# A change to a kernel

A Trainium2 kernel in raw Bass for eight cores. Each change is traced through the code before it is run; then its result is given, and at the end why.

## The inputs

From the reference program:

~~~python
D_MODEL = 1024
BATCH = 16
SEQ = 2048
DEPTH = 2
HEAD_DIM = 64
ROPE_THETA = 10000.0
BLOCK = 128
NORM_EPS = 1e-6
NEG_INF = -1e30
DA_HEADS = D_MODEL // (2 * HEAD_DIM)
DA_QK = DA_HEADS * 2 * HEAD_DIM
DA_V = DA_HEADS * 2 * HEAD_DIM
WINDOW = 128
SW_HEADS = D_MODEL // HEAD_DIM
SW_KV_HEADS = 4
SW_GROUP = SW_HEADS // SW_KV_HEADS
FFN_HIDDEN = ((8 * D_MODEL // 3 + 255) // 256) * 256
N_A = DEPTH // 2
N_B = DEPTH - N_A
def setup_inputs(seed: int = 0) -> dict:
    key = jax.random.key(seed)
    ks = jax.random.split(key, 24)
    f32 = jnp.float32
    def w(k, shape, fan_in):
        return jax.random.normal(k, shape, f32) * (fan_in ** -0.5)
    def gain(k, shape):
        return 1.0 + 0.02 * jax.random.normal(k, shape, f32)
    x = jax.random.normal(ks[0], (BATCH, SEQ, D_MODEL), f32)
    offset = jax.random.randint(ks[1], (BATCH, 1), 0, 4096, dtype=jnp.int32)
    positions = jnp.arange(SEQ, dtype=jnp.int32)[None, :] + offset
    return {
        'x': x,
        'positions': positions,
        'attn_norm': gain(ks[2], (DEPTH, D_MODEL)),
        'ffn_norm': gain(ks[3], (DEPTH, D_MODEL)),
        'w_gate_up': w(ks[4], (DEPTH, D_MODEL, 2 * FFN_HIDDEN), D_MODEL),
        'w_down': w(ks[5], (DEPTH, FFN_HIDDEN, D_MODEL), FFN_HIDDEN),
        'da_w_qkv': w(ks[6], (N_A, D_MODEL, 2 * DA_QK + DA_V), D_MODEL),
        'da_q_norm': gain(ks[7], (N_A, 2, HEAD_DIM)),
        'da_k_norm': gain(ks[8], (N_A, 2, HEAD_DIM)),
        'da_lambda': 0.1 * jax.random.normal(ks[9], (N_A, 4, HEAD_DIM), f32),
        'da_subln': gain(ks[10], (N_A, 2 * HEAD_DIM)),
        'da_w_o': w(ks[11], (N_A, DA_V, D_MODEL), DA_V),
        'kv_norm': gain(ks[12], (D_MODEL,)),
        'w_kv': w(ks[13], (D_MODEL, 2 * SW_KV_HEADS * HEAD_DIM), D_MODEL),
        'k_norm': gain(ks[14], (HEAD_DIM,)),
        'sw_w_q': w(ks[15], (N_B, D_MODEL, SW_HEADS * HEAD_DIM), D_MODEL),
        'sw_q_norm': gain(ks[16], (N_B, HEAD_DIM)),
        'sw_sinks': 0.5 * jax.random.normal(ks[17], (N_B, SW_HEADS), f32),
        'sw_w_o': w(ks[18], (N_B, SW_HEADS * HEAD_DIM, D_MODEL), SW_HEADS * HEAD_DIM),
    }
~~~

## The kernel

This version passes the check below. Parts that the changes do not touch are left out, as marked.

~~~python
import math
from contextlib import ExitStack
import numpy as np
import concourse.bass as bass
import concourse.mybir as mybir
from concourse.bass_utils import run_bass_kernel_spmd
F32 = mybir.dt.float32
BF16 = mybir.dt.bfloat16
I32 = mybir.dt.int32
ALU = mybir.AluOpType
AF = mybir.ActivationFunctionType
AX = mybir.AxisListType
D = 1024
S_LEN = 2048
NSEQ = 2
T = 512
NST = 4
NMT = S_LEN // T
NT = NSEQ * NMT
HID = 2816
NHC = 22
NDN = 11
EPS = 1e-6
NRING = 5
NX = 12
NSTG = 4
LAMBDA_INIT = 0.8 - 0.6 * math.exp(-0.3 * 0)
P_AN0, P_AN1, P_FN0, P_FN1, P_KVN = 0, 8, 16, 24, 32
P_QN0, P_KN0, P_SUB, P_KN1, P_QN1 = 40, 41, 42, 43, 44
P_SINK = 45
P_LAM = 61
P_INVF = 61 + 256
NPC = P_INVF + 1
C_ID, C_MCUR, C_MPREV, C_BONES, C_OMEAN, C_RPERM = 0, 128, 256, 384, 512, 640
NCC = 768
SLABS = ["qk%d" % n for n in range(8)] + ["v0_%d_%d" % (hf, q) for hf in range(2) for q in range(2)]
# ... lines 37 to 39 left out
NSLAB = len(SLABS)
SLAB_ID = {s: i for i, s in enumerate(SLABS)}
def layers(s):
    return s < NT, s >= 1
def job_order(s):
    l0, l1 = layers(s)
    a = [(0, j) for j in range(16 if s == 0 else 8)] if l0 else []
    b = [(1, j) for j in range(10)] if l1 else []
    if l0 and l1:
        out = a[:4] + b[:5] + a[4:5] + b[5:8] + a[5:6] + b[8:] + a[6:]
    else:
        out = a + b
    return out, [(2, j) for j in range(8, 16)] if s + 1 < NT else []
NZ = [len(job_order(s)[0]) for s in range(NT + 1)]
JOBS = [job_order(s)[0] + job_order(s)[1] for s in range(NT + 1)]
JB = [sum(len(j) for j in JOBS[:s]) for s in range(NT + 2)]
def job_tile(s, k):
    return s + (0, -1, 1)[JOBS[s][k][0]]
def raw_banks():
    bank, before, held = [], [], {}
    for s in range(NT + 1):
        for k in range(len(JOBS[s])):
            n = JB[s] + k
            b = (0, 1, 2, 4)[n % 4] if k < NZ[s] else n % 2
            bank.append(b)
            before.append(held.get(b))
            held[b] = n
    return bank, before
RAW, RAW_BEFORE = raw_banks()
def n_values(s):
    l0, l1 = layers(s)
    return (4 if l1 else 0) + (8 if l0 else 0)
VB = [sum(n_values(q) for q in range(s)) for s in range(NT + 2)]
def swa_units(mt):
    units = []
    for st in range(NST):
        blks = [(st * 128, st, C_MPREV)] if 4 * mt + st > 0 else []
        blks.append((128 + st * 128, st + 1, C_MCUR))
        for g in range(2):
            for bi, blk in enumerate(blks):
                units.append((st, g, bi == 0, bi == len(blks) - 1) + blk)
    return units
def att_steps(u):
    return [(h, j) for h in range(8) for j in range(4 * (u % NMT) + 4)]
def prob_bases():
    bw, ba, n = [], [], 0
    for s in range(NT + 1):
        l0, l1 = layers(s)
        bw.append(n)
        n += len(swa_units((s - 1) % NMT)) if l1 else 0
        ba.append(n)
        n += len(att_steps(s)) if l0 else 0
    return bw, ba
PBW, PBA = prob_bases()
def norm_order():
    order = [(0, 0)]
    for s in range(NT + 1):
        l0, l1 = layers(s)
        order += [(3, s - 1)] if l1 else []
        if l0:
            order += [(1, s)] + ([(0, s + 1)] if s + 1 < NT else []) + [(2, s)]
    return {k: i for i, k in enumerate(order)}
def mask_counts():
    out, n = [], 0
    for s in range(NT + 1):
        l0, l1 = layers(s)
        for _ in swa_units((s - 1) % NMT) if l1 else []:
            n += 1
            out.append((n, True))
        for h, j in att_steps(s) if l0 else []:
            diag = j >= 4 * (s % NMT)
            n += int(diag)
            out.append((n, diag))
    return out
MASKED = mask_counts()
NORD = norm_order()
COST = {"raw": 0.87, "bon": 0.22, "rot": 0.22, "sS": 0.22, "sAV": 0.54, "S": 0.22, "AV": 0.54, "t1": 0.35, "t0": 0.35, "ss": 0.22,
        "wo1": 0.87, "g1": 0.87, "u1": 0.87, "wo0": 1.73, "dn1": 2.4, "dn0": 2.4, "nm": 0.7, "g0": 1.73, "u0": 1.73}
def cost(it):
    if it[0] == "gap":
        return it[1]
    if it[0] == "vv":
        return 0.87
    return COST.get(it[0], 0.0)
def weave(a, b):
    ta, tb = sum(map(cost, a)) or 1.0, sum(map(cost, b)) or 1.0
    out, i, j, ca, cb = [], 0, 0, 0.0, 0.0
    while i < len(a) or j < len(b):
        if j == len(b) or (i < len(a) and ca / ta <= cb / tb):
            ca += cost(a[i])
            out.append(a[i])
            i += 1
        else:
            cb += cost(b[j])
            out.append(b[j])
            j += 1
    return [it for it in out if it[0] != "gap"]
def norm_items(k, done_with_sums):
    return done_with_sums + [("rst", k)] + [("nm", k, c) for c in range(8)]
def z_items(s):
    l0, l1 = layers(s)
    n = NZ[s]
    vals = ([("vv", 0, st, 0) for st in range(NST)] if l1 else []) + ([("vv", 1, v, hf) for v in range(8) for hf in range(2)] if l0 else [])
    out = []
    chunks = [("nm", 2, c) for c in range(8)]
    if l1 and not l0:
        out += [("ss", 2, 7), ("rst", 2)] + chunks
    for k in range(n + 3):
        if k < n:
            out.append(("raw", k, 0))
        if 0 <= k - 1 < n:
            out.append(("bon", k - 1))
        if k < n:
            out.append(("raw", k, 1))
        if l0 and l1:
            if k == 0:
                out += [("ss", 2, 7), ("rst", 2)]
            if 1 <= k < 4:
                out += chunks[3 * k - 3:3 * k]
        if k >= n and vals:
            out.append(vals.pop(0))
        if 0 <= k - 3 < n:
            out.append(("rot", k - 3))
        if k >= n and vals:
            out.append(vals.pop(0))
    units = []
    if l1:
        nu = len(swa_units((s - 1) % NMT))
        for k in range(nu + 2):
            if k < nu:
                units.append(("sS", k))
            if 0 <= k - 1 < nu:
                units.append(("smk", k - 1))
            if k >= 2:
                units.append(("sAV", k - 2))
    return out + weave(units, vals) + ([("halo",)] if l1 else [])
def x_items(s):
    l0, l1 = layers(s)
    att, dense, up = [], [], []
    if l0:
        steps = att_steps(s)
        for k in range(len(steps) + 2):
            if k < len(steps):
                att.append(("S", k))
            if 0 <= k - 1 < len(steps) and steps[k - 1][1] >= 4 * (s % NMT):
                att.append(("mk", k - 1))
            if k >= 2:
                h, j = steps[k - 2]
                if j == 0 and h > 0:
                    att.append(("gap", 0.8))
                att.append(("AV", k - 2))
                if j == 1 and h % 2 == 0 and h > 0:
                    att.append(("tail", h // 2 - 1))
    if l1:
        dense += [("gap", 1.0)] + [("t1", st) for st in range(NST)]
        for o in range(8):
            dense.append(("wo1", o, 0))
            if o > 0:
                dense.append(("ss", 3, o - 1))
            dense += [("wo1", o, 1), ("sq", 3, o)]
        dense += norm_items(3, [("gap", 1.0), ("ss", 3, 7), ("gap", 2.0)])
        for i in range(NHC):
            up += [("g1", i, 0), ("g1", i, 1), ("u1", i, 0), ("u1", i, 1)]
    return weave(att, dense + up)
def y_items(s):
    l0, l1 = layers(s)
    nxt = s + 1 < NT
    a, b = [], []
    if l1:
        for o in range(8):
            b += [("dn1", o, 0), ("dn1", o, 1), ("xo", o)]
            if o < 4 and l0:
                b.append(("xr", 4 + o))
    if l0:
        if not l1:
            a += [("xr", 4 + o) for o in range(4)]
        a += [("gap", 6.0), ("tail", 3), ("gap", 5.0)] + [("t0", st) for st in range(NST)] + [("gap", 1.0)]
        for o in range(8):
            a.append(("wo0", o))
            if o > 0:
                a.append(("ss", 1, o - 1))
            a.append(("sq", 1, o))
        a += [("gap", 1.0)] + norm_items(1, [("ss", 1, 7)]) + [("gap", 1.0)]
        if nxt:
            a[a.index(("t0", 3)) + 1:a.index(("t0", 3)) + 1] = [("pos",)] + [("xs", c) for c in range(4)]
    out = weave(a, b)
    if not l0:
        return out
    early = []
    for i in range(NHC):
        early.append(("g0", i))
        if nxt:
            if i == 0:
                early += [("xl", c) for c in range(4)]
            if i < 6:
                early += [("tab", 3 * i + q) for q in range(3)]
            if 3 <= i < 7:
                early += [("sq", 0, 2 * (i - 3)), ("sq", 0, 2 * (i - 3) + 1)]
        early.append(("u0", i))
        if nxt:
            if 3 <= i < 7:
                early += [("ss", 0, 2 * (i - 3)), ("ss", 0, 2 * (i - 3) + 1)]
            if i == 6:
                early.append(("rst", 0))
            if 7 <= i < 11:
                early += [("nm", 0, 2 * (i - 7)), ("nm", 0, 2 * (i - 7) + 1)]
        if i == 10:
            out += early
            early = []
    late = early
    for o in range(8):
        late.append(("dn0", o, 0))
        if o > 0:
            late.append(("ss", 2, o - 1))
        late += [("dn0", o, 1), ("sq", 2, o)]
    keys = []
    for k in range(NZ[s], len(JOBS[s])):
        keys += [("raw", k, 0), ("raw", k, 1), ("gap", 1.5), ("bon", k), ("gap", 1.5), ("rot", k), ("gap", 1.5)]
    return out + weave(keys, late)
PROLOGUE = [("xl", c) for c in range(4)] + [("xs", c) for c in range(4)] + [("pos",)] + [("tab", k) for k in range(18)]
for _c in range(8):
    PROLOGUE += [("sq", 0, _c), ("ss", 0, _c)]
PROLOGUE += [("cast", 0), ("cast", 1), ("rst", 0)] + [("nm", 0, c) for c in range(8)] + [("cast", n) for n in range(2, NRING)]
ITEMS = [z_items(s) + x_items(s) + y_items(s) for s in range(NT + 1)]
def item_slabs(s, it):
    kind = it[0]
    if kind == "raw":
        l, j = JOBS[s][it[1]]
        if l == 1:
            return [(s, "k1" if j < 2 else "q1_%d" % ((j - 2) // 2))]
        return [(s + l // 2, "qk%d" % (j // 2))]
    if kind == "vv":
        return [(s, "v1" if it[1] == 0 else "v0_%d_%d" % (it[2] // 4, it[3]))]
    if kind in ("wo0", "wo1"):
        return [(s, "%s_%d" % (kind, it[1] // 2))]
    if kind in ("g0", "u0", "g1", "u1"):
        return [(s, "gu%s_%d" % (kind[1], it[1]))]
    if kind in ("dn0", "dn1"):
        b = it[1] * NHC + it[2] * 11
        return [(s, "%s_%d" % (kind, k)) for k in range(b // 16, (b + 10) // 16 + 1)]
    return []
def load_order():
    order = []
    for s in range(NT + 1):
        for it in ITEMS[s]:
            order += [k for k in item_slabs(s, it) if k not in order[-400:]]
    return order
LOADS = load_order()
LOAD_ID = {k: n for n, k in enumerate(LOADS)}
CASTS = [name for s, name in LOADS if s == (0 if name in SLABS[:SLAB_ID["k1"]] else 1)]
CAST_ID = {name: m for m, name in enumerate(CASTS)}
FIRST_L1 = SLAB_ID["k1"]
def is_cast(n):
    s, name = LOADS[n]
    return s == (0 if SLAB_ID[name] < FIRST_L1 else 1)
def cast_places():
    last = {}
    for s in range(2):
        for i, it in enumerate(ITEMS[s]):
            for k in item_slabs(s, it):
                last[LOAD_ID[k]] = (s, i)
    places, at = {}, (0, 0)
    for n in range(NRING, len(LOADS)):
        if is_cast(n):
            at = max(at, last[n - NRING])
            places.setdefault(at, []).append(n)
    return places
CAST_AT = cast_places()
SLAB_GAIN = {"k1": P_KVN, "v1": P_KVN}
SLAB_GAIN.update(("q1_%d" % n, P_AN1) for n in range(4))
def build_program():
    nc = bass.Bass("TRN2", target_bir_lowering=False)
    es = ExitStack()
    dr = {}
    dr["x"] = nc.dram_tensor("x", [NT, 128, 8, T], F32, kind="ExternalInput").ap()
    dr["pos"] = nc.dram_tensor("pos", [NSEQ, S_LEN], I32, kind="ExternalInput").ap()
    dr["w"] = nc.dram_tensor("w", [NSLAB, 128, 2048], F32, kind="ExternalInput").ap()
    dr["params"] = nc.dram_tensor("params", [128, NPC], F32, kind="ExternalInput").ap()
    dr["consts"] = nc.dram_tensor("consts", [128, NCC], F32, kind="ExternalInput").ap()
    out_d = nc.dram_tensor("out", [NT, 128, 8, T], F32, kind="ExternalOutput").ap()
    wscr = nc.dram_tensor("wscr", [NSLAB, 128, 2048], BF16).ap()
    def sb(name, shape, dt):
        return es.enter_context(nc.sbuf_tensor(name, shape, dt))
    def sem(name):
        return es.enter_context(nc.semaphore(name))
    KT0 = sb("KT0", [128, 8, S_LEN], BF16)
    V0 = sb("V0", [128, 16, 8, 130], BF16)
    xb = sb("xb", [128, NX, T], F32)
    hA = sb("hA", [128, 8, T], BF16)
    hB = sb("hB", [128, 8, T], BF16)
    hC = sb("hC", [128, 8, T], BF16)
    ob = sb("ob", [128, NST, D], BF16)
    hid = sb("hid", [128, NHC, T], BF16)
    K1T = sb("K1T", [128, 2, 640], BF16)
    V1 = sb("V1", [128, 5, 4, 66], BF16)
    ring = [sb("ring%d" % i, [128, 2048], BF16) for i in range(NRING)]
    PT = [sb("PT%d" % i, [128, 1024], BF16) for i in range(3)]
# ... lines 337 to 342 left out
    rj = [sb("rj", [128, T], F32), gate[1]]
    t1 = [sb("t1_%d" % i, [128, T], F32) for i in range(2)]
    t2 = [sb("t2_%d" % i, [128, T], F32) for i in range(2)]
    stage = ob[:].rearrange("p a b -> p (a b)").bitcast(F32).rearrange("p (c n) -> p c n", c=4)
    et = t1[0][:].rearrange("p (s e) -> p s e", s=4)
    eo = [b[:].rearrange("p (s e) -> p s e", s=4) for b in (t1[1], t2[0], t2[1])]
    sqn = [sb("sqn%d" % i, [128, T], BF16) for i in range(2)]
# ... lines 350 to 361 left out
    ps = es.enter_context(nc.psum_tensor("ps", [128, 8 * 512], F32))
    lamw = rn[:, 0:128].rearrange("p (a d) -> p a d", a=2)
    q1T = hid[:, 0:8, :]
# ... lines 365 to 374 left out
    p_ss, p_raw, p_bon, p_rot, p_v, p_sc, p_av = sem("p_ss"), sem("p_raw"), sem("p_bon"), sem("p_rot"), sem("p_v"), sem("p_sc"), sem("p_av")
# ... lines 376 to 382 left out
    a_v, a_p, a_oln, a_ors, a_par, a_cw = sem("a_v"), sem("a_p"), sem("a_oln"), sem("a_ors"), sem("a_par"), sem("a_cw")
# ... lines 384 to 393 left out
    def bank(b, c0=0, n=512):
        return ps[:, b * 512 + c0: b * 512 + c0 + n]
    def cc(off, n=128):
        return cbf[:, off:off + n]
    def slab_view(n, stride):
        return ring[n % NRING][:].rearrange("p (kc n) -> p kc n", n=stride)
    def xc(t, c):
        return xb[:, (8 * t + c) % NX, :]
    def x_loads(t, c):
        return sum(1 for q in range(t + 1) for k in range(8) if (8 * q + k) % NX == (8 * t + c) % NX)
    def x_ready(t, c):
        return x_in[(8 * t + c) % NX], 16 * x_loads(t, c)
    def x_free(t, c):
        n = x_loads(t, c) - 1
        return (x_out[(8 * t + c) % NX], 16 * n) if n else None
# ... lines 409 to 418 left out
        l1 = s >= 1
# ... lines 420 to 441 left out
    def rot_bank(s, k):
        return 5 + (JB[s] + k) % 2 if k < NZ[s] else 2
    def rope_done(n):
        return (d_rope, (n + 1) // 2), (g_rope, n // 2)
    def rope_row(s, k):
        l, j = JOBS[s][k]
        if l == 1:
            return K1T[:, j, 128:640] if j < 2 else q1T[:, j - 2, :]
        tok0 = (job_tile(s, k) % NMT) * T
        return hC[:, j, :] if j < 8 else KT0[:, j - 8, tok0:tok0 + T]
    def halo_count(t):
        return 2 * (t - t // NMT)
    def pe_program(pe):
        arrived = set()
        def weights(s, name):
            n = LOAD_ID[(s, name)]
            if n not in arrived:
                arrived.add(n)
                if is_cast(n):
                    pe.wait_ge(a_cw, CAST_ID[name] + 1)
                    pe.wait_ge(d_cw, CAST_ID[name] + 1)
                else:
                    pe.wait_ge(ring_in[n % NRING], in_value[n])
            return n
        def project(s, name, colo, act, b, kcs=range(8), h_in=None):
            sv = slab_view(weights(s, name), 256)
            for kc in kcs:
                if h_in:
                    pe.wait_ge(h_in[0], h_in[1] + kc + 1)
                mm = pe.matmul(bank(b), lhsT=sv[:, kc, colo:colo + 128], rhs=act[:, kc, :], start=(kc == 0), stop=(kc == 7))
            return mm
        def stats(t, k, c):
            n = 8 * NORD[(k, t)] + c
            pe.wait_ge(a_sq, n + 1)
            b = {0: 2, 1: 4, 2: 7, 3: 7}[k]
            pe.matmul(bank(b), lhsT=cc(C_OMEAN), rhs=sqn[n % 2][:], start=(c == 0), stop=(c == 7)).then_inc(p_ss, 1)
        def raw(s, k, half):
            n = JB[s] + k
            l, j = JOBS[s][k]
# ... lines 481 to 498 left out
            else:
                mm = project(s, "q1_%d" % ((j - 2) // 2), (j % 2) * 128, hB, b, kcs)
            if half:
                mm.then_inc(p_raw, 1)
        def bones(s, k):
            n = JB[s] + k
            pe.wait_ge(a_qsq, n + 1)
            if n >= 1:
                pe.wait_ge(a_qln, n)
            pe.matmul(bank(3), lhsT=cc(C_BONES), rhs=sqj[n % 2][:], start=True, stop=True).then_inc(p_bon, 1)
        def rotate(s, k):
            n = JB[s] + k
# ... lines 511 to 515 left out
            elif n >= 2:
                pe.wait_ge(d_t2, n - 1)
                if k < 2 and b == 5 and s > 0:
                    pe.wait_ge(d_res[0], 16 * s)
            pe.matmul(bank(b), lhsT=cc(C_RPERM), rhs=qnb[n % 3][:], start=True, stop=True).then_inc(p_rot, 1)
        def values(s, l0, i, half):
            v = i + (4 if l0 and s >= 1 else 0)
            b = (7, 0, 1)[v % 3]
            if half == 0:
                if v >= 3:
                    pe.wait_ge(a_v, VB[s] + v - 2)
                elif v > 0:
                    last = max(n for n in range(JB[s], JB[s] + NZ[s]) if RAW[n] == b)
                    pe.wait_ge(d_qn, last + 1)
            if l0:
                sv = slab_view(weights(s, "v0_%d_%d" % (i // 4, half)), 512)
                st = i % 4
                for kc in range(4):
                    mm = pe.matmul(bank(b), lhsT=hA[:, 4 * half + kc, st * 128:(st + 1) * 128], rhs=sv[:, kc, :],
                                   start=(half == 0 and kc == 0), stop=(half == 1 and kc == 3))
                if half:
                    mm.then_inc(p_v, 1)
            else:
                sv = slab_view(weights(s, "v1"), 256)
                for kc in range(8):
                    mm = pe.matmul(bank(b, 0, 256), lhsT=hB[:, kc, i * 128:(i + 1) * 128], rhs=sv[:, kc, 0:256],
                                   start=(kc == 0), stop=(kc == 7))
                mm.then_inc(p_v, 1)
        def window_scores(s, ui):
            step = PBW[s] + ui
            st, g, first, last, kc0, vblk, moff = swa_units((s - 1) % NMT)[ui]
            if ui == 0:
                for w in rope_done(JB[s] + max(JOBS[s].index((1, j)) for j in range(10)) + 1):
                    pe.wait_ge(*w)
                pe.wait_ge(d_t2, JB[s] + NZ[s])
                if (s - 1) % NMT > 0:
                    pe.wait_ge(g_halo, halo_count(s - 1))
            pe.wait_ge(a_p, step)
            sa = bank(5).rearrange("p (a b) -> p a b", a=4)
            sc = bank(6).rearrange("p (a b) -> p a b", a=4)
            pe.matmul(sa, lhsT=K1T[0:64, g, kc0:kc0 + 128], rhs=q1T[0:64, 4 * g:4 * g + 4, st * 128:(st + 1) * 128], start=True, stop=True)
            pe.matmul(sc, lhsT=K1T[64:128, g, kc0:kc0 + 128], rhs=q1T[64:128, 4 * g:4 * g + 4, st * 128:(st + 1) * 128],
                      start=True, stop=True, tile_position=(64, 0)).then_inc(p_sc, 1)
        def window_values(s, ui):
            step = PBW[s] + ui
            st, g, first, last, kc0, vblk, moff = swa_units((s - 1) % NMT)[ui]
            pt = PT[step % 3]
            pe.wait_ge(d_mask, MASKED[step][0])
            if ui == 0:
                pe.wait_ge(a_v, VB[s] + 4)
                pe.wait_ge(d_qn, JB[s] + NZ[s])
            for half in range(2):
                for i in range(4):
                    hd = 4 * (2 * g + half) + i
                    b, q = divmod(hd, 6)
                    if first and q == 0 and 4 * (s - 1) + st > 0:
                        pe.wait_ge(d_ob1, 3 * (4 * (s - 1) + st - 1) + b + 1)
                    p0 = half * 512 + i * 128
                    mm = pe.matmul(bank(2 + b, q * 68, 65), lhsT=pt[:, p0:p0 + 128], rhs=V1[:, vblk, 2 * g + half, 0:65],
                                   start=first and q == 0, stop=last, skip_group_check=True)
            mm.then_inc(p_av, 1)
        def scores(u, k):
            mt = u % NMT
            h, j = att_steps(u)[k]
            step = PBA[u] + k
            st0 = max(0, j - 4 * mt)
            N = (NST - st0) * 128
            if k == 0:
                for w in rope_done(JB[u] + NZ[u]):
                    pe.wait_ge(*w)
            if step > 0:
                pe.wait_ge(a_p, step)
            pe.matmul(bank(5, 0, N), lhsT=KT0[0:64, h, j * 128:(j + 1) * 128], rhs=hC[0:64, h, st0 * 128:T], start=True, stop=True)
            pe.matmul(bank(6, 0, N), lhsT=KT0[64:128, h, j * 128:(j + 1) * 128], rhs=hC[64:128, h, st0 * 128:T],
                      start=True, stop=True, tile_position=(64, 0)).then_inc(p_sc, 1)
        def attend(u, k):
            mt = u % NMT
            h, j = att_steps(u)[k]
            step = PBA[u] + k
            st0 = max(0, j - 4 * mt)
            pt = PT[step % 3]
            if MASKED[step][1]:
                pe.wait_ge(d_mask, MASKED[step][0])
            elif k + 2 >= len(att_steps(u)):
                pe.wait_ge(a_p, step + 1)
            if k == 0:
                pe.wait_ge(a_v, VB[u + 1])
                if u == 2:
                    pe.wait_ge(g_init, 5)
                if u > 0:
                    pe.wait_ge(d_ob1, 12 * u)
            for b in range(3):
                if j == 0 and h > 0:
                    pe.wait_ge(d_av, 3 * (8 * u + h - 1) + b + 1)
                groups = [(st, b) for st in range(st0, 3)] if b < 2 else [(3, 0), (3, 1)]
                for st, c in groups:
                    p0 = c * 512 + (st - st0) * 128
                    q = st if b < 2 else c
                    mm = pe.matmul(bank(2 + b, q * 129, 129), lhsT=pt[:, p0:p0 + 128], rhs=V0[:, j, h, 0:129],
                                   start=(j == 0 and q == 0), stop=(j == 4 * mt + st), skip_group_check=True)
            mm.then_inc(p_av, 1)
        def transposes(t, l, st):
# ... lines 618 to 631 left out
        def out_proj(s, l, o, kcs):
            t = s - l
            if o == 0 and kcs[0] == 0:
                pe.wait_ge(a_tr[l], 4 * t + 4)
            if o >= 2 and kcs[0] == 0:
                pe.wait_ge(d_res[l], 16 * t + o - 1)
            mm = project(s, "wo%d_%d" % (l, o // 2), (o % 2) * 128, hB, (2 if l == 0 else 0) + o % 2, kcs)
            if kcs[-1] == 7:
                mm.then_inc(p_wo[l], 1)
        def gate_up0(u, i, up):
            n = NHC * u + i
            if i >= 2:
                if up:
                    pe.wait_ge(d_hid[0], n - 1)
                else:
                    pe.wait_ge(a_sg[0], n - 1)
            elif up and i == 1 and u > 0:
                pe.wait_ge(d_res[1], 16 * u)
            mm = project(u, "gu0_%d" % i, 128 * up, hC, 4 + 2 * (i % 2) + up, h_in=(d_h[1], 8 * u) if i == 0 and not up else None)
            mm.then_inc(p_u[0] if up else p_g[0], 1)
        def gate_up1(s, i, up, half):
            t = s - 1
            q = 2 * i + up
            if half == 0 and q >= 3:
                if (q - 3) % 2:
                    pe.wait_ge(d_hid[1], NHC * t + (q - 3) // 2 + 1)
                else:
                    pe.wait_ge(d_sg1, NHC * t + (q - 3) // 2 + 1)
            mm = project(s, "gu1_%d" % i, 128 * up, hA, (0, 1, 7)[q % 3], range(4 * half, 4 * half + 4),
                         h_in=(d_h[3], 8 * t) if q == 0 else None)
            if half:
                mm.then_inc(p_u[1] if up else p_g[1], 1)
        def down(s, l, o, half):
            t = s - l
            if half == 0:
                if o == 0:
                    pe.wait_ge(d_hid[l], NHC * t + NHC - 1)
                elif o == 1:
                    pe.wait_ge(d_hid[l], NHC * t + NHC)
                else:
                    pe.wait_ge(d_res[l], 16 * t + 8 + o - 1)
            for kc in range(11 * half, 11 * half + 11):
                k, i = divmod(o * NHC + kc, 16)
                if o == 0 and kc == NHC - 1:
# ... lines 676 to 679 left out
                if i == 15 and k < NDN - 1:
                    mm.then_inc(p_dsl[l], 1)
            if half:
                mm.then_inc(p_dn[l], 1)
        def do(s, it):
            kind = it[0]
            if kind == "raw":
                raw(s, it[1], it[2])
            elif kind == "bon":
                bones(s, it[1])
            elif kind == "rot":
                rotate(s, it[1])
            elif kind == "vv":
                values(s, it[1], it[2], it[3])
            elif kind == "sS":
                window_scores(s, it[1])
            elif kind == "sAV":
                window_values(s, it[1])
            elif kind == "S":
                scores(s, it[1])
            elif kind == "AV":
                attend(s, it[1])
            elif kind == "t1":
                transposes(s - 1, 1, it[1])
            elif kind == "t0":
                transposes(s, 0, it[1])
            elif kind == "wo1":
                out_proj(s, 1, it[1], range(4 * it[2], 4 * it[2] + 4))
            elif kind == "wo0":
                out_proj(s, 0, it[1], range(8))
            elif kind == "g0" or kind == "u0":
                gate_up0(s, it[1], int(kind == "u0"))
# ... lines 712 to 719 left out
        for it in PROLOGUE:
            if it[0] == "ss":
                stats(0, 0, it[2])
        for s in range(NT + 1):
            zs = len(z_items(s))
            for n, it in enumerate(ITEMS[s]):
                if it[0] == "ss":
                    k = it[1]
                    t = {0: s + 1, 1: s, 2: s - 1 if n < zs else s, 3: s - 1}[k]
# ... lines 729 to 731 left out
    def act_program(act):
        def square(t, k, c):
# ... lines 734 to 745 left out
            if n >= 2:
                act.wait_ge(p_ss, n - 1)
            act.activation(out=sqn[n % 2][:], in_=src, func=AF.Square).then_inc(a_sq, 1)
        def recip_root(t, k):
            m = NORD[(k, t)]
            b = {0: 2, 1: 4, 2: 7, 3: 7}[k]
            act.wait_ge(p_ss, 8 * m + 8)
            if k == 0 and t > 0:
                act.wait_ge(d_h[1], 8 * t)
            act.activation(out=rn[:], in_=bank(b), func=AF.Ln, bias=epsb[:, 0:1], scale=1.0).then_inc(a_ln, 1)
            act.wait_ge(a_ln, m + 1)
            act.activation(out=rn[:], in_=rn[:], func=AF.Exp, scale=-0.5).then_inc(a_rst, 1)
        def job_square(n):
            act.wait_ge(p_raw, n + 1)
            act.activation(out=sqj[n % 2][:], in_=bank(RAW[n]), func=AF.Square).then_inc(a_qsq, 1)
        def job_root(n):
            r = rj[n % 2]
            act.wait_ge(p_bon, n + 1)
            if n >= 2:
                act.wait_ge(d_qn, n - 1)
            act.activation(out=r[:], in_=bank(3), func=AF.Ln, bias=epsb[:, 0:1], scale=1.0).then_inc(a_qln, 1)
            act.wait_ge(a_qln, n + 1)
            act.activation(out=r[:], in_=r[:], func=AF.Exp, scale=-0.5).then_inc(a_qrs, 1)
        def values(s, l0, i):
            v = i + (4 if l0 and s >= 1 else 0)
            b = (7, 0, 1)[v % 3]
            act.wait_ge(p_v, VB[s] + v + 1)
            if l0:
                j, hf = 4 * (s % NMT) + i % 4, i // 4
                act.activation(out=V0[:, j, 4 * hf:4 * hf + 4, 0:128], in_=bank(b).rearrange("p (h e) -> p h e", h=4), func=AF.Copy).then_inc(a_v, 1)
            else:
                if i == 0 and (s - 1) % NMT > 0:
                    act.wait_ge(g_halo, halo_count(s - 1))
                act.activation(out=V1[:, 1 + i, :, 0:64], in_=bank(b, 0, 256).rearrange("p (g d) -> p g d", g=4), func=AF.Copy).then_inc(a_v, 1)
        def probs(step, N):
            act.wait_ge(p_sc, step + 1)
            if step >= 3:
                act.wait_ge(p_av, step - 2)
            act.activation(out=PT[step % 3][:].rearrange("p (c n) -> p c n", c=2)[:, :, 0:N],
                           in_=ps[:, 5 * 512:7 * 512].rearrange("p (c n) -> p c n", c=2)[:, :, 0:N], func=AF.Exp, scale=0.125).then_inc(a_p, 1)
        def tail(u, k):
            n = 4 * u + k
            r = ssq[n % 2]
            act.wait_ge(d_ssq, 2 * n + 2)
            act.activation(out=r[:], in_=r[:], func=AF.Ln, bias=eps128[:, 0:1], scale=1.0).then_inc(a_oln, 1)
            act.wait_ge(a_oln, n + 1)
            act.activation(out=r[:], in_=r[:], func=AF.Exp, scale=-0.5).then_inc(a_ors, 1)
        def transposed(t, l, st):
            act.wait_ge(p_tr[l], 4 * t + st + 1)
            dst = hB[:, :, st * 128:(st + 1) * 128]
            src = bank((5 if l == 0 else 0) + st % 2).bitcast(BF16).rearrange("p (c t) -> p c t", c=8)
            if l == 0:
                act.activation(out=dst, in_=src, func=AF.Copy, scale=subg[:, 0:1]).then_inc(a_tr[0], 1)
            else:
                act.activation(out=dst, in_=src, func=AF.Copy).then_inc(a_tr[1], 1)
        def gate0(u, i):
            n = NHC * u + i
            act.wait_ge(p_g[0], n + 1)
            if i >= 2:
                act.wait_ge(d_hid[0], n - 1)
            act.activation(out=sgb[:, i % 2, :], in_=bank(4 + 2 * (i % 2)), func=AF.Silu).then_inc(a_sg[0], 1)
        def gate1(t, i):
            n = NHC * t + i
            act.wait_ge(p_g[1], n + 1)
            if i >= 2:
                act.wait_ge(d_hid[1], n - 1)
            act.activation(out=gate[i % 2][:], in_=bank((0, 1, 7)[(2 * i) % 3]), func=AF.Tanh, scale=0.5).then_inc(a_sg[1], 1)
        def table(t, k):
            if k == 9 or k == 17:
                act.wait_ge(d_tab, 18 * t + k + 1)
                dst = sinT if k == 9 else cosT
                act.activation(out=dst[t % 2][:], in_=t2[0][:], func=AF.Sin, scale=float(2 * np.pi)).then_inc(a_sin, 1)
        def cast(n):
            m, name = CAST_ID[LOADS[n][1]], LOADS[n][1]
# ... lines 820 to 824 left out
            if name in SLAB_GAIN:
                for kc in range(4):
                    g = SLAB_GAIN[name] + kc
                    last = act.activation(out=ring[n % NRING][:, kc * 256:kc * 256 + 256],
                                          in_=wst[m % NSTG][:, kc // 2, kc % 2 * 256:kc % 2 * 256 + 256], func=AF.Copy, scale=prm[:, g:g + 1])
                last.then_inc(a_cw, 1)
            else:
                act.activation(out=ring[n % NRING][:, 0:1024].rearrange("p (a n) -> p a n", a=2), in_=wst[m % NSTG][:, 0:2, :],
                               func=AF.Copy).then_inc(a_cw, 1)
        act.wait_ge(d_par, 2)
        act.activation(out=lam2[:], in_=lam2[:], func=AF.Exp).then_inc(a_par, 1)
        act.activation(out=esink[:], in_=prm[:, P_SINK:P_SINK + 16], func=AF.Exp).then_inc(a_par, 1)
        act.wait_ge(g_init, 4)
        act.wait_ge(d_par, 5)
        for it in PROLOGUE:
# ... lines 840 to 847 left out
        for s in range(NT + 1):
            zs = len(z_items(s))
            for n, it in enumerate(ITEMS[s]):
                kind = it[0]
                if kind in ("sq", "rst"):
                    t = {0: s + 1, 1: s, 2: s - 1 if n < zs else s, 3: s - 1}[it[1]]
                    if kind == "sq":
                        square(t, it[1], it[2])
                    else:
                        recip_root(t, it[1])
                elif kind == "raw" and it[2] == 1:
                    job_square(JB[s] + it[1])
                elif kind == "bon":
                    job_root(JB[s] + it[1])
                elif kind == "vv" and it[1] == it[3]:
                    values(s, it[1], it[2])
                elif kind == "sS":
                    probs(PBW[s] + it[1], 512)
                elif kind == "S":
                    h, j = att_steps(s)[it[1]]
                    probs(PBA[s] + it[1], (NST - max(0, j - 4 * (s % NMT))) * 128)
                elif kind == "tail":
                    tail(s, it[1])
                elif kind == "t1":
                    transposed(s - 1, 1, it[1])
                elif kind == "t0":
                    transposed(s, 0, it[1])
                elif kind == "g0":
                    gate0(s, it[1])
                elif kind == "g1" and it[2] == 1:
                    gate1(s - 1, it[1])
                elif kind == "tab":
                    table(s + 1, it[1])
                for k in CAST_AT.get((s, n), ()):
                    cast(k)
    def dve_program(dve):
        def table(t, k):
            n = 18 * t
            ta, tb, ti = t1[0], t2[0], t1[1][:].bitcast(I32)
            if k == 0:
                dve.wait_ge(pos_in, 16 * (t + 1))
# ... lines 889 to 924 left out
        def job_norm(s, k):
            n = JB[s] + k
            l, j = JOBS[s][k]
            gcol = (P_QN0 if j < 8 else P_KN0) if l != 1 else (P_KN1 if j < 2 else P_QN1)
            dve.wait_ge(a_qrs, n + 1)
            if n >= 3:
                dve.wait_ge(p_rot, n - 2)
                dve.wait_ge(g_t1, n - 2)
            dve.scalar_tensor_tensor(out=qnb[n % 3][:], in0=bank(RAW[n]), scalar=prm[:, gcol:gcol + 1], in1=rj[n % 2][:],
                                     op0=ALU.mult, op1=ALU.mult).then_inc(d_qn, 1)
        def job_rope(s, k):
# ... lines 936 to 941 left out
            if n % 2 == 0:
                if l == 1 and j < 2 and (s - 1) % NMT > 0:
                    dve.wait_ge(g_halo, halo_count(s - 1))
                dve.wait_ge(g_t1, n + 1)
                dve.wait_ge(d_t2, n + 1)
                dve.tensor_tensor(out=rope_row(s, k), in0=t1[n % 2][:], in1=t2[n % 2][:], op=ALU.add).then_inc(d_rope, 1)
        def window_out(t, st, b):
            n = 12 * t + 3 * st + b
            dn = den[n % 2]
            nh = 4 if b == 2 else 6
            ov = bank(2 + b, 0, nh * 68).rearrange("p (h e) -> p h e", e=68)
            if n >= 2:
                dve.wait_ge(d_ob1, n - 1)
            dve.tensor_tensor(out=dn[:, 0:nh], in0=ov[:, :, 64], in1=esink[:, 6 * b:6 * b + nh], op=ALU.add).then_inc(d_den, 1)
            dve.wait_ge(d_den, 2 * n + 1)
            dve.reciprocal(out=dn[:, 0:nh], in_=dn[:, 0:nh]).then_inc(d_den, 1)
            dve.wait_ge(d_den, 2 * n + 2)
            dst = ob[:, st, 6 * b * 64:(6 * b + nh) * 64].rearrange("p (h d) -> p h d", h=nh)
            dve.tensor_tensor(out=dst, in0=ov[:, :, 0:64], in1=dn[:, 0:nh].unsqueeze(2).to_broadcast([128, nh, 64]),
                              op=ALU.mult).then_inc(d_ob1, 1)
        def window_values(s, ui):
            st, g, first, last = swa_units((s - 1) % NMT)[ui][:4]
            if last:
                dve.wait_ge(p_av, PBW[s] + ui + 1)
                if g == 0:
                    window_out(s - 1, st, 0)
                else:
                    window_out(s - 1, st, 1)
                    window_out(s - 1, st, 2)
        def mask(step, moff, nq):
            pt = PT[step % 3][:].rearrange("p (c q n) -> p c q n", c=2, n=128)[:, :, 0:nq, :]
            dve.wait_ge(a_p, step + 1)
            dve.tensor_tensor(out=pt, in0=pt, in1=cc(moff).unsqueeze(1).unsqueeze(1).to_broadcast([128, 2, nq, 128]),
                              op=ALU.mult).then_inc(d_mask, 1)
        psa = ps[:, 2 * 512:4 * 512].rearrange("p (c n) -> p c n", c=2)[:, :, 0:387].rearrange("p c (s e) -> p c s e", e=129)
        psb = bank(4, 0, 258).rearrange("p (c e) -> p c e", e=129)
        def head_out(u, k):
            h, j = att_steps(u)[k]
            if j < 4 * (u % NMT) + 3:
                return
            n = 8 * u + h
            r, o = rs[n % 2], eo[n % 3]
            dve.wait_ge(p_av, PBA[u] + k + 1)
            dve.reciprocal(out=r[:, :, 0:3], in_=psa[:, :, :, 128]).then_inc(d_rc, 1)
            dve.reciprocal(out=r[:, :, 3], in_=psb[:, :, 128]).then_inc(d_rc, 1)
# ... lines 987 to 1006 left out
        def tail(u, k):
            m = 4 * u + k
            dve.wait_ge(a_ors, m + 1)
            if k == 0 and u > 0:
                dve.wait_ge(p_tr[1], 4 * u)
            for i in range(2):
                n = 2 * m + i
                h = 2 * k + i
                dve.tensor_tensor(out=ob[:, :, h * 128:(h + 1) * 128], in0=eo[n % 3],
                                  in1=ssq[m % 2][:, i, :].unsqueeze(2).to_broadcast([128, 4, 128]), op=ALU.mult).then_inc(d_ob, 1)
        def residual(t, l, part, o):
            if l == 0 and part == 0:
                dve.wait_ge(*x_ready(t, o))
            dve.wait_ge((p_dn if part else p_wo)[l], 8 * t + o + 1)
            b = ((2, 0), (4, 7))[part][l] + (o % 2 if l == 0 or part == 0 else -7 * (o % 2))
            dve.tensor_tensor(out=xc(t, o), in0=xc(t, o), in1=bank(b), op=ALU.add).then_inc(d_res[l], 1)
        def gate1(t, i):
            n = NHC * t + i
            dve.wait_ge(a_sg[1], n + 1)
            dve.scalar_tensor_tensor(out=gate[i % 2][:], in0=gate[i % 2][:], scalar=1.0, in1=bank((0, 1, 7)[(2 * i) % 3]),
                                     op0=ALU.add, op1=ALU.mult).then_inc(d_sg1, 1)
        def up1(t, i):
            n = NHC * t + i
            dve.wait_ge(p_u[1], n + 1)
            dve.wait_ge(d_sg1, n + 1)
            dve.scalar_tensor_tensor(out=hid[:, i, :], in0=gate[i % 2][:], scalar=0.5, in1=bank((0, 1, 7)[(2 * i + 1) % 3]),
                                     op0=ALU.mult, op1=ALU.mult).then_inc(d_hid[1], 1)
        def up0(u, i):
            n = NHC * u + i
            dve.wait_ge(p_u[0], n + 1)
            dve.wait_ge(a_sg[0], n + 1)
            dve.tensor_tensor(out=hid[:, i, :], in0=sgb[:, i % 2, :], in1=bank(5 + 2 * (i % 2)), op=ALU.mult).then_inc(d_hid[0], 1)
# ... lines 1039 to 1066 left out
        for it in PROLOGUE:
# ... lines 1068 to 1112 left out
    def pool_program(pool):
        def job_cos(s, k):
            n = JB[s] + k
            l, j = JOBS[s][k]
            pool.wait_ge(d_qn, n + 1)
            if n >= 2:
                pool.wait_ge(*((g_rope, n // 2) if n % 2 else (d_rope, n // 2)))
            pool.tensor_tensor(out=t1[n % 2][:], in0=qnb[n % 3][:], in1=cosT[job_tile(s, k) % 2][:], op=ALU.mult).then_inc(g_t1, 1)
        def job_sum(s, k):
            n = JB[s] + k
            if n % 2:
                pool.wait_ge(d_t2, n + 1)
                pool.wait_ge(g_t1, n + 1)
                pool.tensor_tensor(out=rope_row(s, k), in0=t1[n % 2][:], in1=t2[n % 2][:], op=ALU.add).then_inc(g_rope, 1)
        def halo(t):
            if t % NMT < NMT - 1:
                pool.wait_ge(p_av, PBW[t + 1] + len(swa_units(t % NMT)))
                pool.tensor_copy(out=K1T[:, :, 0:128], in_=K1T[:, :, 512:640]).then_inc(g_halo, 1)
                pool.tensor_copy(out=V1[:, 0, :, 0:64], in_=V1[:, 4, :, 0:64]).then_inc(g_halo, 1)
        def x_in_place(t, c):
            if x_free(t, c):
                pool.wait_ge(*x_free(t, c))
            pool.dma_start(out=xc(t, c), in_=dr["x"][t][:, c, :]).then_inc(x_in[(8 * t + c) % NX], 16)
        def x_staged(t, i):
            if t > 0:
                pool.wait_ge(p_tr[0], 4 * t)
            pool.dma_start(out=stage[:, i, :], in_=dr["x"][t][:, 4 + i, :]).then_inc(st_in[i], 16)
        def positions(t):
            if t > 0:
                pool.wait_ge(d_ob, 8 * t)
            q, m = divmod(t, NMT)
            ti = t1[1][:].bitcast(I32)
            pool.dma_start(out=ti, in_=dr["pos"][q:q + 1, m * T:(m + 1) * T].partition_broadcast(128)).then_inc(pos_in, 16)
        def store(t, o):
            pool.wait_ge(d_res[1], 16 * t + 8 + o + 1)
            pool.dma_start(out=out_d[t][:, o, :], in_=xc(t, o)).then_inc(x_out[(8 * t + o) % NX], 16)
# ... lines 1149 to 1153 left out
        for it in PROLOGUE:
# ... lines 1155 to 1192 left out
        def stage_weights(m):
            if m < NSLAB:
                if m >= NSTG:
                    sp.wait_ge(a_cw, m - NSTG + 1)
                    sp.wait_ge(d_cw, m - NSTG + 1)
                sp.dma_start(out=wst[m % NSTG], in_=dr["w"][SLAB_ID[CASTS[m]]].rearrange("p (a n) -> p a n", a=4)).then_inc(w_in[m % NSTG], 16)
# ... lines 1199 to 1228 left out
def host_pack(inputs):
    f = np.float32
    prm = np.zeros((128, NPC), f)
    def pc(v):
        return np.ascontiguousarray(np.asarray(v, f).reshape(8, 128).T)
# ... lines 1234 to 1241 left out
    prm[:, P_KN1] = np.tile(np.asarray(inputs["k_norm"], f), 2)
    prm[:, P_QN1] = np.tile(np.asarray(inputs["sw_q_norm"], f)[0], 2)
# ... lines 1244 to 1246 left out
    prm[:, P_INVF] = np.tile(inv, 4)
# ... lines 1248 to 1254 left out
    R = np.zeros((128, 128), f)
# ... lines 1256 to 1264 left out
    def cols(w):
        n = w.shape[1] // 256
        return w.reshape(8, 128, n, 256).transpose(2, 1, 0, 3).reshape(n, 128, 2048)
# ... lines 1268 to 1283 left out
def pack_x(x):
    return np.ascontiguousarray(x.reshape(NT, T, 8, 128).transpose(0, 3, 2, 1))
def unpack_out(o):
    return o.reshape(NT, 128, 8, T).transpose(0, 3, 2, 1).reshape(NSEQ, S_LEN, D)
_PROG = {}
# ... lines 1289 to 1310 left out
~~~

## The check

Each version is built for the chip and then run in the instruction-level simulator with its race detector on. The run must end, and the outputs must be finite and agree with the reference within bounds. A version can fail by a data race, a semaphore race, a deadlock, NaN or inf, wrong values, a read of memory that it has not written, or a refusal by the build. The simulator fills memory that was never written with NaN and refuses most reads of bytes that still belong to an earlier tile.

## Change 1, to the kernel above

~~~diff
--- before.py
+++ after.py
@@ -113,7 +113,7 @@
     return out
 MASKED = mask_counts()
 NORD = norm_order()
-COST = {"raw": 0.87, "bon": 0.22, "rot": 0.22, "sS": 0.22, "sAV": 0.54, "S": 0.22, "AV": 0.54, "t1": 0.35, "t0": 0.35, "ss": 0.22,
+COST = {"raw": 0.87, "bon": 0.22, "rot": 0.22, "sS": 0.22, "sAV": 0.48, "S": 0.22, "AV": 0.48, "t1": 0.35, "t0": 0.35, "ss": 0.22,
         "wo1": 0.87, "g1": 0.87, "u1": 0.87, "wo0": 1.73, "dn1": 2.4, "dn0": 2.4, "nm": 0.7, "g0": 1.73, "u0": 1.73}
 def cost(it):
     if it[0] == "gap":
@@ -167,11 +167,13 @@
         nu = len(swa_units((s - 1) % NMT))
         for k in range(nu + 2):
             if k < nu:
-                units.append(("sS", k))
+                units.append(("sS", k, 0))
             if 0 <= k - 1 < nu:
                 units.append(("smk", k - 1))
             if k >= 2:
                 units.append(("sAV", k - 2))
+            if k < nu:
+                units.append(("sS", k, 1))
     return out + weave(units, vals) + ([("halo",)] if l1 else [])
 def x_items(s):
     l0, l1 = layers(s)
@@ -180,7 +182,7 @@
         steps = att_steps(s)
         for k in range(len(steps) + 2):
             if k < len(steps):
-                att.append(("S", k))
+                att.append(("S", k, 0))
             if 0 <= k - 1 < len(steps) and steps[k - 1][1] >= 4 * (s % NMT):
                 att.append(("mk", k - 1))
             if k >= 2:
@@ -190,6 +192,8 @@
                 att.append(("AV", k - 2))
                 if j == 1 and h % 2 == 0 and h > 0:
                     att.append(("tail", h // 2 - 1))
+            if k < len(steps):
+                att.append(("S", k, 1))
     if l1:
         dense += [("gap", 1.0)] + [("t1", st) for st in range(NST)]
         for o in range(8):
@@ -200,7 +204,8 @@
         dense += norm_items(3, [("gap", 1.0), ("ss", 3, 7), ("gap", 2.0)])
         for i in range(NHC):
             up += [("g1", i, 0), ("g1", i, 1), ("u1", i, 0), ("u1", i, 1)]
-    return weave(att, dense + up)
+    n = att.index(("S", 18, 0)) if l0 and l1 and s % NMT < NMT - 1 else 0
+    return weave(att[:n], dense if n else []) + weave(att[n:], up if n else dense + up)
 def y_items(s):
     l0, l1 = layers(s)
     nxt = s + 1 < NT
@@ -254,7 +259,7 @@
         late += [("dn0", o, 1), ("sq", 2, o)]
     keys = []
     for k in range(NZ[s], len(JOBS[s])):
-        keys += [("raw", k, 0), ("raw", k, 1), ("gap", 1.5), ("bon", k), ("gap", 1.5), ("rot", k), ("gap", 1.5)]
+        keys += [("raw", k, 0), ("raw", k, 1), ("gap", 2.0), ("bon", k), ("gap", 6.0), ("rot", k), ("gap", 1.5)]
     return out + weave(keys, late)
 PROLOGUE = [("xl", c) for c in range(4)] + [("xs", c) for c in range(4)] + [("pos",)] + [("tab", k) for k in range(18)]
 for _c in range(8):
@@ -298,6 +303,8 @@
         for i, it in enumerate(ITEMS[s]):
             for k in item_slabs(s, it):
                 last[LOAD_ID[k]] = (s, i)
+                if it[0] == "vv" and it[3] == 1:
+                    last[LOAD_ID[(s, k[1][:-1] + "0")]] = (s, i)
     places, at = {}, (0, 0)
     for n in range(NRING, len(LOADS)):
         if is_cast(n):
@@ -541,21 +548,21 @@
                     mm = pe.matmul(bank(b, 0, 256), lhsT=hB[:, kc, i * 128:(i + 1) * 128], rhs=sv[:, kc, 0:256],
                                    start=(kc == 0), stop=(kc == 7))
                 mm.then_inc(p_v, 1)
-        def window_scores(s, ui):
+        def window_scores(s, ui, half):
             step = PBW[s] + ui
             st, g, first, last, kc0, vblk, moff = swa_units((s - 1) % NMT)[ui]
-            if ui == 0:
+            if ui == 0 and half == 0:
                 for w in rope_done(JB[s] + max(JOBS[s].index((1, j)) for j in range(10)) + 1):
                     pe.wait_ge(*w)
                 pe.wait_ge(d_t2, JB[s] + NZ[s])
                 if (s - 1) % NMT > 0:
                     pe.wait_ge(g_halo, halo_count(s - 1))
-            pe.wait_ge(a_p, step)
-            sa = bank(5).rearrange("p (a b) -> p a b", a=4)
-            sc = bank(6).rearrange("p (a b) -> p a b", a=4)
-            pe.matmul(sa, lhsT=K1T[0:64, g, kc0:kc0 + 128], rhs=q1T[0:64, 4 * g:4 * g + 4, st * 128:(st + 1) * 128], start=True, stop=True)
-            pe.matmul(sc, lhsT=K1T[64:128, g, kc0:kc0 + 128], rhs=q1T[64:128, 4 * g:4 * g + 4, st * 128:(st + 1) * 128],
-                      start=True, stop=True, tile_position=(64, 0)).then_inc(p_sc, 1)
+            if step > 0:
+                pe.wait_ge(a_p, 2 * step - 1 + half)
+            p0 = 64 * half
+            pe.matmul(bank(5 + half).rearrange("p (a b) -> p a b", a=4), lhsT=K1T[p0:p0 + 64, g, kc0:kc0 + 128],
+                      rhs=q1T[p0:p0 + 64, 4 * g:4 * g + 4, st * 128:(st + 1) * 128], start=True, stop=True,
+                      tile_position=(p0, 0)).then_inc(p_sc, 1)
         def window_values(s, ui):
             step = PBW[s] + ui
             st, g, first, last, kc0, vblk, moff = swa_units((s - 1) % NMT)[ui]
@@ -574,20 +581,20 @@
                     mm = pe.matmul(bank(2 + b, q * 68, 65), lhsT=pt[:, p0:p0 + 128], rhs=V1[:, vblk, 2 * g + half, 0:65],
                                    start=first and q == 0, stop=last, skip_group_check=True)
             mm.then_inc(p_av, 1)
-        def scores(u, k):
+        def scores(u, k, half):
             mt = u % NMT
             h, j = att_steps(u)[k]
             step = PBA[u] + k
             st0 = max(0, j - 4 * mt)
             N = (NST - st0) * 128
-            if k == 0:
+            if k == 0 and half == 0:
                 for w in rope_done(JB[u] + NZ[u]):
                     pe.wait_ge(*w)
             if step > 0:
-                pe.wait_ge(a_p, step)
-            pe.matmul(bank(5, 0, N), lhsT=KT0[0:64, h, j * 128:(j + 1) * 128], rhs=hC[0:64, h, st0 * 128:T], start=True, stop=True)
-            pe.matmul(bank(6, 0, N), lhsT=KT0[64:128, h, j * 128:(j + 1) * 128], rhs=hC[64:128, h, st0 * 128:T],
-                      start=True, stop=True, tile_position=(64, 0)).then_inc(p_sc, 1)
+                pe.wait_ge(a_p, 2 * step - 1 + half)
+            p0 = 64 * half
+            pe.matmul(bank(5 + half, 0, N), lhsT=KT0[p0:p0 + 64, h, j * 128:(j + 1) * 128], rhs=hC[p0:p0 + 64, h, st0 * 128:T],
+                      start=True, stop=True, tile_position=(p0, 0)).then_inc(p_sc, 1)
         def attend(u, k):
             mt = u % NMT
             h, j = att_steps(u)[k]
@@ -597,7 +604,7 @@
             if MASKED[step][1]:
                 pe.wait_ge(d_mask, MASKED[step][0])
             elif k + 2 >= len(att_steps(u)):
-                pe.wait_ge(a_p, step + 1)
+                pe.wait_ge(a_p, 2 * step + 2)
             if k == 0:
                 pe.wait_ge(a_v, VB[u + 1])
                 if u == 2:
@@ -692,11 +699,11 @@
             elif kind == "vv":
                 values(s, it[1], it[2], it[3])
             elif kind == "sS":
-                window_scores(s, it[1])
+                window_scores(s, it[1], it[2])
             elif kind == "sAV":
                 window_values(s, it[1])
             elif kind == "S":
-                scores(s, it[1])
+                scores(s, it[1], it[2])
             elif kind == "AV":
                 attend(s, it[1])
             elif kind == "t1":
@@ -777,12 +784,11 @@
                 if i == 0 and (s - 1) % NMT > 0:
                     act.wait_ge(g_halo, halo_count(s - 1))
                 act.activation(out=V1[:, 1 + i, :, 0:64], in_=bank(b, 0, 256).rearrange("p (g d) -> p g d", g=4), func=AF.Copy).then_inc(a_v, 1)
-        def probs(step, N):
-            act.wait_ge(p_sc, step + 1)
-            if step >= 3:
+        def probs(step, half, N):
+            act.wait_ge(p_sc, 2 * step + half + 1)
+            if step >= 3 and half == 0:
                 act.wait_ge(p_av, step - 2)
-            act.activation(out=PT[step % 3][:].rearrange("p (c n) -> p c n", c=2)[:, :, 0:N],
-                           in_=ps[:, 5 * 512:7 * 512].rearrange("p (c n) -> p c n", c=2)[:, :, 0:N], func=AF.Exp, scale=0.125).then_inc(a_p, 1)
+            act.activation(out=PT[step % 3][:, 512 * half:512 * half + N], in_=bank(5 + half, 0, N), func=AF.Exp, scale=0.125).then_inc(a_p, 1)
         def tail(u, k):
             n = 4 * u + k
             r = ssq[n % 2]
@@ -862,10 +868,10 @@
                 elif kind == "vv" and it[1] == it[3]:
                     values(s, it[1], it[2])
                 elif kind == "sS":
-                    probs(PBW[s] + it[1], 512)
+                    probs(PBW[s] + it[1], it[2], 512)
                 elif kind == "S":
                     h, j = att_steps(s)[it[1]]
-                    probs(PBA[s] + it[1], (NST - max(0, j - 4 * (s % NMT))) * 128)
+                    probs(PBA[s] + it[1], it[2], (NST - max(0, j - 4 * (s % NMT))) * 128)
                 elif kind == "tail":
                     tail(s, it[1])
                 elif kind == "t1":
@@ -970,7 +976,7 @@
                     window_out(s - 1, st, 2)
         def mask(step, moff, nq):
             pt = PT[step % 3][:].rearrange("p (c q n) -> p c q n", c=2, n=128)[:, :, 0:nq, :]
-            dve.wait_ge(a_p, step + 1)
+            dve.wait_ge(a_p, 2 * step + 2)
             dve.tensor_tensor(out=pt, in0=pt, in1=cc(moff).unsqueeze(1).unsqueeze(1).to_broadcast([128, 2, nq, 128]),
                               op=ALU.mult).then_inc(d_mask, 1)
         psa = ps[:, 2 * 512:4 * 512].rearrange("p (c n) -> p c n", c=2)[:, :, 0:387].rearrange("p c (s e) -> p c s e", e=129)
~~~

### Trace

1. The hunks, in order.
 - COST: "sAV" and "AV" fall to 0.48. Only `weave` reads it, so only the interleaving moves.
 - `z_items`: "sS" becomes two items, the second after ("sAV", k-2).
 - `x_items`: "S" becomes two items, with half 1 after the AV item. A split at ("S",18,0) puts `dense` before it and `up` after it.
 - `y_items`: the gaps before "bon" and "rot" within a key job become 2.0 and 6.0, which shifts raw items (qk slabs) against the late gu0/dn0 slabs.
 - `cast_places`: the half-0 v0 slab gets its last-use place at the half-1 item.
 - `window_scores`, `scores`: one matmul per call (bank 5 or 6), one p_sc increment each, a new a_p threshold.
 - `attend`, `mask`: thresholds become 2*step+2.
 - `probs`: one activation per half, one a_p increment each.
 - Dispatchers on TensorE and ScalarE: they pass the half.

2. Semaphore counts. Writer: `probs` does `.then_inc(a_p, 1)` per half, and ScalarE meets (k,0),(k,1),(k+1,0) in item order. After step q, half h, a_p = 2q+h+1. TensorE waits `a_p, 2 * step - 1 + half`.
 - Step 1 half 0 waits 1, which is step 0 half 0, the last reader of bank 5.
 - Step 1 half 1 waits 2, the last reader of bank 6.
 - Step 40 half 0 waits 79 = 2*39+0+1.
 - Step 0 skips the wait; in s=0 the `rope_done` waits stand before it.
 p_sc: `probs` waits 2*step+half+1. For step 0 that is 1 and 2; for step 40, 81 and 82. Both counters rise from one engine, in its own order. Numbering runs through PBW and PBA, which count steps, so window and dense steps share the doubled scale.

3. Is bank 6 written by S(k+1,1), or bank 5 by S(k+1,0), while ScalarE reads the same bank? Each half's threshold covers exactly the reader of its own bank. The other half lies in a different bank, and the Trainium skill (PSUM page) reports that accesses to different banks run clean. The two row tiles, at (0,0) and (64,0), write banks 5 and 6, never one bank. AV matmuls between them write banks 2 to 4. No collision follows.

4. Probabilities before AV. For unmasked steps before the last two, `attend` has no wait of its own. PE order is S(k,0), AV(k-2), S(k,1). S(k,0) waited for a_p ≥ 2*step_k-1. AV(k-2) needs both halves of step_k-2, which is 2*(step_k-2)+2 = 2*step_k-2. The margin is one: for step 10, 19 against 18. The last two steps are masked (diagonal) or wait 2*step+2. Masked steps wait d_mask, and `mask` waits 2*step+2, both halves. Window steps always wait d_mask.

5. Reuse of PT, three buffers. `probs` waits `p_av, step - 2` only on half 0; step 5 waits 3, so steps 0 to 2 are read and PT[2] is free. Half 1 comes later on the same ScalarE program, after that wait has passed. The output `512 * half : 512 * half + N` is the region the old two-plane view wrote, and for N=128 it matches `mask` and `attend`, whose columns start at c*512. The input is bank 5+half, N columns, all written by the matching matmul.

6. Does the new item order close a cycle? Within iteration k: S(k,0), mk(k-1), AV(k-2), perhaps tail, S(k,1).
 - mk(k-1) needs S(k-1,1), issued in the previous iteration.
 - AV at a head's first step needs d_av from `head_out` at the preceding AV item; VectorE reaches it after mk(k-2), which needs S(k-2,1).
 - tail on ScalarE now sits between the halves of step k. It waits d_ssq for heads whose final AV is several iterations back; VectorE before it needs nothing of S(k,1). Part of `head_out` is left out.
 - S(k,1) waits only for step k-1.
 Every printed wait points to an earlier item, so no cycle appears.

7. `units` woven with `vals`. Could sAV 0 wait for a_v = VB+4 before the four "vv",0 items? The loop over k = n..n+2 pops up to two per iteration, six in all, so those four are issued before the weave. Six-minus-four l0 items also go; the other 14 are woven in order. ScalarE copies at hf=1, and V0 is needed only in `attend`, after the weave. This one is settled by the pops.

8. The split in `x_items`. For s=1..7 with s%4<3, the fewest steps are 8*4=32, so ("S",18,0) exists. s=3 and s=7 give n=0 and `weave([], [])` is empty. For s=0 and s=8 the guard fails. att order stays and dense still precedes up. VectorE `tail` with k=0 waits p_tr[1] ≥ 4u: for mt=0 the tail item falls at k=11, while the four t1 items lie about 2.4 into a dense cost near 27, so they are earlier. For mt=1 and mt=2 the tail comes after the split, hence after all of dense. Banks 0, 1 and 7 of dense and up are disjoint from 2 to 6. ss 3 still follows sq 3.

9. Key gaps and the five-slot ring. Does a qk slab n outlive the first use of slab n+5? The keys total is 8*11.68=93.4. One slab lives from raw(k,0) to raw(k+1,1), 12.55 of it, a share of 0.134. The old share was 7.55/53.4=0.141, so the span shrinks. Late work is about 78, so the span holds about 10.5. In the gate part that is about three 3.46-cost slabs, four first uses at the edge. In dn0, five items are 55 chunks, at most four new slabs. So n+5 starts after n ends. Rope, bones and rot keep their per-job order. `raw`, `rotate` and `sp_program` are partly left out.

10. `cast_places`. For ("vv",1,v,1) the key is "v0_x_1"; `k[1][:-1] + "0"` gives "v0_x_0", which is in LOADS. l1 items have it[3]=0 and are skipped. The place moves from vv(3,0) to vv(3,1), where `mm.then_inc(p_v, 1)` stands. A cast waiting for p_v at the old place would block ScalarE ahead of score items TensorE must pass first; the new place avoids that. The cast is still early enough: slab v0_x_0 plus five lies beyond v0_x_1, whose uses go along with these items. The release test in `cast` is left out.

11. Unchanged waits. The printed lines hold no further a_p or p_sc wait in the old scale. `transposes` is left out; t0 writes banks 5 and 6, and the final AVs have already waited for both halves of the last steps. Matmul operands at partitions 0:64 and 64:128 match tile_position (0,0) and (64,0), and outputs start at partition 0.

12. Weighing. No printed line yields a race, cycle or stale read. The riskiest access is AV(k-2) reading PT with no wait of its own; S(k,0)'s a_p ≥ 2*step-1 closes it by one count. Remaining risk lies in the left-out loops, above all an order dependence around casts and the ring. The forecast is a pass.

Verdict before the run: it passes the check (chance of passing: 86 in 100).

### Result

The version passed the check. It also gave the right result on a Trainium2 chip.

## Why change 1 passed

A near version deadlocked:

~~~text
DeadlockException: Deadlock detected!
simulate(): machine quiescent with 5 timeline(s) still parked — deadlock:
  Core 0: PE waits for DVE, DVE waits for PE.
  Core 0: PE is stuck at I-2255 (EventSemaphore, just before kernel.py:579): d_mask (Sem202) is 44 and must be >= 45. DVE I-34859 (TensorTensor, kernel.py:978) would add 1, but comes 3 instructions after I-34856, where DVE is stuck; 335 more instructions would add to it.
  Core 0: DVE is stuck at I-34856 (EventSemaphore, just before kernel.py:1057): p_v (Sem149) is 19 and must be >= 20. PE I-2268 (Matmult, kernel.py:539) would add 1, but comes 13 instructions after I-2255, where PE is stuck; 76 more instructions would add to it.
[cut]
~~~

From that version to this one:

~~~diff
--- before.py
+++ after.py
@@ -304,4 +304,6 @@
             for k in item_slabs(s, it):
                 last[LOAD_ID[k]] = (s, i)
+                if it[0] == "vv" and it[3] == 1:
+                    last[LOAD_ID[(s, k[1][:-1] + "0")]] = (s, i)
     places, at = {}, (0, 0)
     for n in range(NRING, len(LOADS)):
~~~

The near version broke at a cast's position on VectorE. A cast reuses the ring slot of slab n-5, so it waits until that slab has been read. The half-0 slab v0_1_0 is last read at `("vv", 1, 7, 0)`, but for these values `p_v` counts only at `if half: mm.then_inc(p_v, 1)`. The wait itself is left out; the message shows VectorE parked on `p_v` 20, which is VB[1] + 12 = 8 + 12, the value of `("vv", 1, 7, 1)`.

In s=1 the new costs weave `(7,0)`, smk12, sAV11, `("sS", 13, 1)`, smk13, sAV12, `(7,1)`. Unit 12 is step 44, so sAV12 needs `d_mask` 45. In the near version the cast sat at `(7,0)`, ahead of smk12: VectorE waited for `(7,1)`, and TensorE waited for smk12 before reaching it. That is the message's pair, 44 against 45 and 19 against 20.

`last[LOAD_ID[(s, k[1][:-1] + "0")]] = (s, i)` puts the cast after `(7,1)`, so smk12 runs first. The kernel before change 1 had no such line: its costs wove smk12 before `(7,0)`, and sAV12 alone needed to pass. The rule comes from code and message: an engine must not wait on an increment that TensorE issues only after waiting for a later item of that engine.

The trace in hindsight. Step 10 decided it, and it holds only in part. False: "would block ScalarE ahead of score items TensorE must pass first". In the span the step names, `(3,0)` to `(3,1)` in s=1, the score items are `("sS", 5, 1)` and `("sS", 6, 0)`; they wait `a_p` 74 and 75, both made before `(3,0)`. In the span of the message, `(7,0)` to `(7,1)`, the score item `("sS", 13, 1)` is step 45 and waits `a_p` 90, made by step 44 half 1 before `(7,0)`. The blocked engine that closed the cycle was VectorE, at the cast ahead of smk12, with TensorE parked at sAV12. The step never walked VectorE or the v0_1 items, where the message lies. Step 12 ranked a one-count PT margin above this and left casts as remaining risk. Steps 6, 9 and 10 rested partly on left-out lines. Step 6's "several iterations back" is also off: a tail in iteration k follows AV(k-2) at j=1, and the later head's final AV is AV(k-4), only two iterations back. The other counts recompute. The pass, in the simulator and on the chip, settles the doubt about casts for this order.

To carry over. When reweaving items or costs, check each cast placed at a slab's last read against the semaphore that releases it: if the increment comes at a later item, walk every engine between the two for work that TensorE needs first.
